# A change to a kernel

A Trainium2 kernel in Tile. Each change is traced through the code before it is run; then its result is given, and at the end why.

## The inputs

From the reference program:

~~~python
D_MODEL = 1024
BATCH = 1
SEQ = 256
DEPTH = 2
CHUNK = 64
WINDOW = 128
WIN_CHUNKS = WINDOW // CHUNK
BAND = (WIN_CHUNKS + 1) * CHUNK
HEAD_DIM = 64
ATTN_WIDTH = D_MODEL // 2
N_Q_HEADS = ATTN_WIDTH // HEAD_DIM
N_KV_HEADS = N_Q_HEADS // 4
KV_WIDTH = N_KV_HEADS * HEAD_DIM
LRU_WIDTH = D_MODEL
LRU_BLOCKS = 16
LRU_BLOCK = LRU_WIDTH // LRU_BLOCKS
CONV_WIDTH = 4
LRU_C = 8.0
N_MEM = 256
MEM_HEADS = 4
MEM_WIDTH = D_MODEL // 2
MEM_HEAD_DIM = MEM_WIDTH // MEM_HEADS
N_BRANCH = 3
D_FF = 11 * D_MODEL // 4
EPS = 1e-6
IN_WIDTH = ATTN_WIDTH + 2 * KV_WIDTH + 2 * LRU_WIDTH + MEM_WIDTH + N_BRANCH * D_MODEL
DEPTH_2 = 1
ATT_PATTERNS = ((128, 1), (512, 4), (2048, 16))
N_ATT_GROUPS = 3
HEADS_PER_GROUP = 4
ATT_HEADS = N_ATT_GROUPS * HEADS_PER_GROUP
ATT_WIDTH = ATT_HEADS * HEAD_DIM
ATT_OUT_WIDTH = HEADS_PER_GROUP * HEAD_DIM
REL_BUCKETS = 32
REL_MAX_DIST = 2048
RWKV_HEADS = 8
RWKV_HEAD_DIM = 64
RWKV_WIDTH = RWKV_HEADS * RWKV_HEAD_DIM
DECAY_LORA = 64
def setup_inputs(seed=0):
    out = dict(first_inputs(seed))
    for name, value in second_inputs(seed + 1).items():
        if name != "x":
            out[name + "_2"] = value
    return out
def setup_inputs(seed=0):
    import zlib
    import numpy as np
    out = dict(_drawn_inputs(seed))
    spreads = {}
    factors = {'attn_sinks': 3.327,
     'lru_ba': 4.538,
     'lru_bx': 3.173,
     'mem_norm': 2.995,
     'q_norm_gain_2': 8.0,
     'k_norm_gain_2': 8.0,
     'rwkv_w_up_2': 2.938,
     'rwkv_ln_b_2': 4.74,
     'b_group_router_2': 23.426,
     'rwkv_a0_2': 2.764,
     'b_expert_router_2': 3.284}
    for name, (base, spread) in spreads.items():
        noise = np.random.default_rng([zlib.crc32(name.encode()), seed]).standard_normal(out[name].shape)
        drawn = base * np.exp(spread * noise) if base else spread * noise
        out[name] = jnp.asarray(drawn.astype(out[name].dtype))
    for name, factor in factors.items():
        out[name] = (out[name] * factor).astype(out[name].dtype)
    return out
~~~

## The kernel

This version passes the check below. Parts that the changes do not touch are left out, as marked.

~~~python
import math
from contextlib import ExitStack
import numpy as np
import concourse.bass as bass, concourse.tile as tile
from concourse import mybir
F32=mybir.dt.float32; F32R=mybir.dt.float32r
AF=mybir.ActivationFunctionType; ALU=mybir.AluOpType; AX=mybir.AxisListType
PSUM=bass.MemoryType.PSUM
P=128
D=1024
def fm(a):
    return np.ascontiguousarray(np.asarray(a).reshape(-1,128).T)
def tiles(W):
    K,N=W.shape
    return W.reshape(K//128,128,N//128,128).transpose(2,0,1,3)
# ... lines 16 to 52 left out
    def add(s,name,a):
        s.at[name]=(s.n,s.n+a.shape[1]); s.n+=a.shape[1]; s.parts.append(np.ascontiguousarray(a,dtype=np.float32) if a.dtype!=np.float32 else a)
# ... lines 55 to 79 left out
    T=lambda a: np.ascontiguousarray(np.asarray(a)[0].T.reshape(8,128,256).transpose(1,0,2))
# ... lines 81 to 94 left out
class Stream:
    def __init__(s,c,dram): s.c=c; s.dram=dram; s.pos=0; s.reached=None; s.turns=None
    def begin(s,h):
        if h==0: s.raw=s.c.ring.tile([P,2048],F32,tag="ring",name="raw")
        s.c.nc.sync.dma_start(out=s.raw[:,h*1024:h*1024+1024],in_=s.dram[0][:,h*1024:h*1024+1024])
    def _load(s):
        c=s.c; nc=c.nc; i=s.pos
        if i and i%16==0:
            with c.tc.high_priority() if i>16 else ExitStack():
                s.raw=c.ring.tile([P,2048],F32,tag="ring",name="raw")
                s.ins=nc.sync.dma_start(out=s.raw,in_=s.dram[i//16]).ins
        if i%8==0:
            with c.tc.high_priority():
                s.wh=c.wsp.tile([P,1024],F32R,tag="wh",name="wh"); s.wl=c.wsp.tile([P,1024],F32R,tag="wl",name="wl")
                r=s.raw[:,(i%16)*128:(i%16)*128+1024]
                nc.scalar.copy(s.wh,r)
                e=nc.gpsimd if s.turns and s.turns[i//8%len(s.turns)] else nc.vector
                e.tensor_tensor(s.wl,r,s.wh.bitcast(F32),op=ALU.subtract)
            if s.reached: s.reached(s.wh)
    def next(s,n=1):
        s._load()
        o=(s.pos%8)*128; s.pos+=n
        return s.wh[:,o:o+128*n],s.wl[:,o:o+128*n]
W5=[P,512]
def slot(c,tag,shape=None):
    f=c.view[tag]; t=f.pop(0); f.append(t)
    return t if shape==W5 else t.rearrange("p (a b) -> p a b",a=2)
def parts(t): return [t[:,a:a+512] for a in range(0,t.shape[1],512)]
def pst(c,tag,name,shape=None): return c.where["p",tag].tile(shape or [P,2,256],F32,tag=tag,name=name,bufs=c.PT[tag])
def blk(c,tag,name,dt=F32,shape=None):
    if tag in c.view: return slot(c,tag,shape)
    return c.where["b",tag].tile(shape or [P,2,256],dt,tag=tag,name=name,bufs=c.BT[tag])
def bc(r,n=2): return r.unsqueeze(1).to_broadcast([P,n,256])
def flat(t): return t.rearrange("p a b -> p (a b)")
def mm3(c,ps,X,k,start,stop):
    nc=c.nc; XH,XL=X; wh,wl=c.st.next()
    nc.tensor.matmul(ps,wh,XH[k],start=start,stop=False)
    nc.tensor.matmul(ps,wh,XL[k],start=False,stop=False)
    nc.tensor.matmul(ps,wl,XH[k],start=False,stop=stop)
def mmc(c,ps,X,k,start,stop):
    nc=c.nc; wh,wl=c.st.next()
    nc.tensor.matmul(flat(ps),wh,X.cat(k),start=start,stop=False)
    nc.tensor.matmul(ps[:,0,:],wl,X[0][k],start=False,stop=stop)
def gemm_tile(c,K,X,name,o,tag="d"):
# ... lines 139 to 144 stand in the diff
    ps=[pst(c,"d" if j<3 else "a",name) for j in range(len(outs))]
    for k0 in range(0,8,2):
        for j in range(len(outs)):
            for k in (k0,k0+1): mmc(c,ps[j],X,k,k==0,k==7)
    for z,o in zip(ps,outs): both(c,z,o)
def gemm_pair(c,K,X,name="g",n=2,tag="d"):
    ps=pst(c,tag,name)
    for j in range(n):
        for k in range(K): mm3(c,ps[:,j,:],X,k,k==0,k==K-1)
    return ps
def gemm_first(c,X,name,n=4):
    ps=[pst(c,"d" if j<3 else "a",name)[:,0,:] for j in range(n)]
    for k0 in range(0,8,2):
        for j in range(n):
            for k in (k0,k0+1): mm3(c,ps[j],X,k,k==0,k==7)
    return ps
def gemm_last(c,K,X,name):
    ps=[pst(c,"d",name)[:,0,:] for j in range(2)]
    for j in range(2):
        for k in range(K): mm3(c,ps[j],X,k,k==0,k==K-1)
    return ps
def halves(ps,*ts):
    if isinstance(ps,list): return [(ps[i],i,1)+tuple(t[:,i,:] for t in ts) for i in range(len(ps))]
    return [(ps,0,2)+ts]
def scaled(c,t,ps,R):
    for s,i,n,o in halves(ps,t): c.nc.vector.tensor_tensor(o,s,R if n==1 else bc(R),op=ALU.mult)
def add_out(c,t,ps,x,R):
    v=c.nc.vector
    for s,i,n,o,xi in halves(ps,t,x):
        if R is None: v.scalar_tensor_tensor(o,s,0.5,xi,op0=ALU.mult,op1=ALU.add)
        else:
            v.scalar_tensor_tensor(o,s,0.5,R if n==1 else bc(R),op0=ALU.mult,op1=ALU.mult)
            v.tensor_tensor(o,xi,o,op=ALU.add)
C4=[P,2,2,256]
def split_cat(c,x,tag):
    t=blk(c,tag,"hl",F32R,C4)
    c.nc.scalar.copy(t[:,:,0,:],x)
# ... lines 182 to 193 left out
def add_tile(c,t,x,R):
    v=c.nc.vector
    if R is None: v.scalar_tensor_tensor(t,t,0.5,x,op0=ALU.mult,op1=ALU.add)
# ... lines 197 to 199 left out
def split_scaled(c,xs,g,tag):
    nc=c.nc
    H=[];L=[]
    for j,x in enumerate(xs):
        h=blk(c,tag,"xh",F32R); lo=blk(c,tag,"xl",F32R)
        for i in range(2):
            k=2*j+i
            nc.scalar.activation(h[:,i,:],x[:,i,:],AF.Copy,scale=g[:,k:k+1])
            nc.vector.scalar_tensor_tensor(lo[:,i,:],x[:,i,:],g[:,k:k+1],h[:,i,:].bitcast(F32),op0=ALU.mult,op1=ALU.subtract)
        H.append(h);L.append(lo)
    return FMt(H),FMt(L)
def split(c,x,tag):
    nc=c.nc
    h=blk(c,tag,"h",F32R); lo=blk(c,tag,"l",F32R)
    nc.scalar.copy(h,x)
    nc.vector.tensor_tensor(lo,x,h.bitcast(F32),op=ALU.subtract)
    return h,lo
def row_scale(c,xs,eps=1e-6,spread=True):
# ... lines 218 to 226 left out
    ps=pst(c,"r","psn")
# ... lines 228 to 237 left out
    Rb=c.sm.tile([P,256],F32,tag="rb",name="rb",bufs=2)
    nc.vector.tensor_copy(Rb,ps[:,1,:])
    return Rb,rt
def ffn(c,xs,g):
    nc=c.nc
    X=scaled_cat(c,xs,g); Rb,_=row_scale(c,xs)
    T=[]
    for p in range(11):
        t=blk(c,"t","t"); u=blk(c,"t","u")
        if p==0: gemm_begin(c,X,"g",[z[:,i,:] for z in (t,u) for i in range(2)])
        else:
            for i in range(2): gemm_tile(c,8,X,"g",t[:,i,:],"da"[i])
        nc.vector.tensor_tensor(t,t,bc(Rb),op=ALU.mult)
        nc.scalar.activation(t,t,AF.Silu)
        if p:
            for i in range(2): gemm_tile(c,8,X,"u",u[:,i,:],"da"[i])
        nc.vector.tensor_tensor(t,t,u,op=ALU.mult)
        T.append(split_cat(c,t,"hid"))
    X=Cat(T)
    ys=[]
    for p in range(4):
        t=xblk(c)
        for i in range(2):
            gemm_tile(c,22,X,"d",t[:,i,:]); add_tile(c,t[:,i,:],xs[p][:,i,:],Rb)
# ... lines 262 to 278 left out
    T=lambda n: c.kl.tile([P,16],F32,name=n)
# ... lines 280 to 293 left out
def mem_kv(c,l,ins):
# ... lines 295 to 298 left out
    if l==0:
        Rb,rt=row_scale(c,mem)
        c.Rmb=c.kl.tile([P,256],F32,name="Rmb"); nc.vector.tensor_copy(c.Rmb,Rb)
        c.rmt=c.kl.tile([P,2],F32,name="rmt"); nc.vector.tensor_copy(c.rmt,rt)
    X=split_scaled(c,mem,vec(c,('mem_norm',l)),"lru")
    ks=[]
    for p in range(2):
        ps=gemm_pair(c,8,X,"mk")
        k=blk(c,"kv","mk"); scaled(c,k,ps,c.Rmb); ks.append(k)
    ps=[pst(c,"d",f"mv{t}",W5) for t in range(2)]
# ... lines 309 to 316 left out
    for t in range(2):
        v=blk(c,"kv","mv",F32,W5)
        nc.vector.tensor_scalar(v,ps[t],c.rmt[:,t:t+1],None,op0=ALU.mult); vs.append(v)
    return FMt(ks),vs
def lru_gates(c,l,xr,bd):
# ... lines 322 to 324 left out
    for p in range(4):
        o=blk(c,"lru","xc")
        for i in range(2):
            k=2*p+i; x=xr[p]
# ... lines 329 to 332 left out
    hs=[]; ba=vec(c,('lru_ba',l)); bx=vec(c,('lru_bx',l)); A=[];U=[];M=[]
    for p in range(4):
# ... lines 335 to 351 left out
        A.append(tr);U.append(tg);M.append(mu)
    one=c.sm.tile([P,1],F32,tag="one",name="one",bufs=1)
    v.tensor_scalar(one,M[3][:,0,0:1],0.0,1.0,op0=ALU.mult,op1=ALU.add)
    for mu in M: nc.scalar.activation(mu,mu,AF.Sqrt,bias=one)
    for a,tg,mu in zip(A,U,M):
# ... lines 357 to 361 left out
def win_attention(c,l,q,k,vT):
# ... lines 363 to 374 left out
        ps=pst(c,"a","ws",W5)
# ... lines 376 to 392 left out
    for ip in range(2):
        po=pst(c,"a","wo")
# ... lines 395 to 405 left out
                nc.tensor.matmul(po[sl,ii,:],vtok[:,0,sl],T[:,0:256],start=True,stop=False)
                nc.tensor.matmul(po[sl,ii,128:256],vtok[:,1,sl],T[:,256:384],start=False,stop=True)
        out.append(split(c,po,"at"))
    return FMt([o[0] for o in out]),FMt([o[1] for o in out])
def mem_attention(c,cq,kv):
    nc=c.nc; v=nc.vector
    k,vs=kv; sc=128.0**-0.5
    den=c.sm.tile([P,4,2],F32,tag="mden",name="mden",bufs=1)
    nm=c.sm.tile([P,4,2],F32,tag="mnm",name="mnm",bufs=1)
    out=[]
    for hp in range(2):
        po=pst(c,"a","mo")
        for hh in range(2):
            h=2*hp+hh
            ps=pst(c,"a","ms")
            for b in range(2):
                nc.tensor.matmul(ps[:,b,:],cq[h][:,b*128:b*128+128],k[h],start=True,stop=True)
            v.tensor_reduce(nm[:,h,:],ps,AX.X,ALU.max)
            v.tensor_scalar(nm[:,h,:],nm[:,h,:],-sc,None,op0=ALU.mult)
            s=blk(c,"at","s")
            for b in range(2):
                nc.scalar.activation(s[:,b,:],ps[:,b,:],AF.Exp,scale=sc,bias=nm[:,h,b:b+1],accum_out=den[:,h,b:b+1])
            v.reciprocal(den[:,h,:],den[:,h,:])
            for b in range(2):
                v.tensor_scalar(s[:,b,:],s[:,b,:],den[:,h,b:b+1],None,op0=ALU.mult)
            pt=pst(c,"a","mpt",[P,2,2,128])
            for kb in range(2):
                for b in range(2): nc.tensor.transpose(pt[:,kb,b,:],s[:,b,kb*128:kb*128+128],c.ident)
            T=blk(c,"at","mT"); nc.scalar.copy(T.rearrange("p a b -> p (a b)"),pt.rearrange("p a b c -> p (a b c)"))
            for kb in range(2):
                nc.tensor.matmul(po[:,hh,:],vs[kb][:,h*128:h*128+128],T[:,kb,:],start=(kb==0),stop=(kb==1))
        out.append(split(c,po,"at"))
    return FMt([o[0] for o in out]),FMt([o[1] for o in out])
def mixer(c,l,xs,ins):
    nc=c.nc; v=nc.vector
    X=scaled_cat(c,xs,vec(c,('mix_norm',l))); Rb,_=row_scale(c,xs)
# ... lines 442 to 461 stand in the diff
        y=blk(c,"g","y")
        for i in range(2): gemm_tile(c,8,X,"yr",y[:,i,:])
        v.tensor_tensor(y,y,bc(Rb),op=ALU.mult)
        z=blk(c,"t","z"); nc.scalar.activation(z,y,AF.Square)
        v.scalar_tensor_tensor(z,z,1/0.044715,y,op0=ALU.add,op1=ALU.mult)
        nc.scalar.activation(z,z,AF.Tanh,scale=0.044715*float(np.sqrt(2/np.pi)))
        v.scalar_tensor_tensor(z,z,1.0,y,op0=ALU.add,op1=ALU.mult)
        v.scalar_tensor_tensor(z,z,0.5,hs[p],op0=ALU.mult,op1=ALU.mult)
        LH.append(split_cat(c,z,"hid"))
    lr=Cat(LH)
    gb=vec(c,('gate_bias',l))
    gt=[]; gtt={}; GT=(0,1,2,3,4,4,5,5,0,1,2,3)
    for p in range(12):
        m=GT[p]
        if m not in gtt: gtt[m]=[blk(c,"hid","gt",F32,C4),0]
        t=gtt[m][0][:,gtt[m][1]]; gtt[m][1]+=1
        for i in range(2): gemm_tile(c,8,X,"gt",t[:,i,:])
        v.tensor_tensor(t,t,bc(Rb),op=ALU.mult)
        for i in range(2): nc.scalar.activation(t[:,i,:],t[:,i,:],AF.Tanh,scale=0.5,bias=gb[:,2*p+i:2*p+i+1])
        gt.append(t)
    MH=[]
# ... lines 483 to 489 stand in the diff
            m=g
        MH.append(split_cat(c,m,"hid"))
    return out_products(c,Cat(MH),xs,[xblk(c) for p in range(4)])
def out_products(c,M,xs,ts):
    gemm_begin(c,M,"wo",[t[:,i,:] for t in ts[:2] for i in range(2)])
    for p in range(4):
        for i in range(2):
            if p>1: gemm_tile(c,8,M,"wo",ts[p][:,i,:])
            add_tile(c,ts[p][:,i,:],xs[p][:,i,:],None)
    return ts
CB={"X":4,"t":4,"n":3}; CP={"d":3}
LB={"hid":11,"g":8,"lru":12,"at":9,"kv":4}; LP={"a":3,"r":2}
NX=6; NRING=2; NW=3
def pools(c,ex):
    tc=c.tc
    c.where={}; c.BT={}; c.PT={}
    c.kp=ex.enter_context(tc.tile_pool(name="kp",bufs=1))
    c.xp=ex.enter_context(tc.tile_pool(name="xp",bufs=1,reuse_waits="tile"))
    c.ep=ex.enter_context(tc.tile_pool(name="ep",bufs=1,reuse_waits="tile"))
    c.view={"x":parts(c.xp.tile([P,2048],F32,tag="xa",name="xa"))+parts(c.xp.tile([P,1024],F32,tag="xb",name="xb"))}
    c.ring=ex.enter_context(tc.tile_pool(name="ring",bufs=NRING))
    c.dr=ex.enter_context(tc.tile_pool(name="dr",bufs=1,space=bass.MemoryType.DRAM))
def phase(c,ex,name,BT,PT):
    tc=c.tc
    c.sm=ex.enter_context(tc.tile_pool(name="sm"+name,bufs=2,reuse_waits="tile"))
    c.kl=ex.enter_context(tc.tile_pool(name="kl"+name,bufs=1,reuse_waits="tile"))
    if BT: blocks(c,ex,name,BT)
    if PT: banks(c,ex,name,PT)
def banks(c,ex,name,PT):
    c.PT.update(PT)
    p=ex.enter_context(c.tc.tile_pool(name="ps"+name,bufs=1,space=PSUM,reuse_waits="tile"))
    for t in PT: c.where["p",t]=p
def blocks(c,ex,name,BT,side="left"):
    c.BT.update(BT)
    b=ex.enter_context(c.tc.tile_pool(name="blk"+name,bufs=1,side=side,reuse_waits="tile"))
    for t in BT: c.where["b",t]=b
def xblk(c,name="x",shape=None): return slot(c,"x",shape)
def layers(c,ins):
# ... lines 528 to 535 left out
    for l in range(c.nl):
# ... lines 537 to 540 left out
        c.kv=mem_kv(c,l,ins)
# ... lines 542 to 546 left out
    I=lambda n: np.asarray(inp[n+'_2'][0])
# ... lines 548 to 572 left out
    I=lambda n: np.asarray(inp[n+'_2'])
# ... lines 574 to 584 left out
    same=(s//32==t//32)
# ... lines 586 to 595 left out
RB={"rw":20,"hc":1}; AB={"A0":1,"A1":1,"A2":1,"A3":1}; HP={"r":3,"a":2}
# ... lines 597 to 605 left out
    ps=pst(c,"r","psn")
# ... lines 607 to 624 left out
    return R[1],R[0],r[:,2:4]
def hyb_consts(c,ins):
    nc=c.nc; v=nc.vector
    c.hc=blk(c,"hc","hc",F32,[P,1026]); nc.scalar.dma_start(out=c.hc,in_=ins['hc'])
    c.H={n:c.hc[:,a:b] for n,(a,b) in HC.items()}
    T=lambda n,w: c.kp.tile([P,w],F32,name=n)
    c.gfg1=T("gfg1",8); v.tensor_tensor(c.gfg1,vec(c,'final_norm'),vec(c,'norm1'),op=ALU.mult)
    c.omu=T("omu",15); v.tensor_scalar(c.omu,vec(c,'mu'),-1.0,1.0,op0=ALU.mult,op1=ALU.add)
    c.hw0=T("hw0",4); v.tensor_scalar(c.hw0,vec(c,'w0'),0.5,None,op0=ALU.mult)
    c.ha0=T("ha0",4); v.tensor_scalar(c.ha0,vec(c,'a0'),0.5,None,op0=ALU.mult)
    c.ka2=vec(c,'k_a')
    c.oka=T("oka",4); v.tensor_scalar(c.oka,c.ka2,-1.0,1.0,op0=ALU.mult,op1=ALU.add)
    c.qkg=T("qkg",3); v.scalar_tensor_tensor(c.qkg,vec(c,'qg'),0.125,vec(c,'kg'),op0=ALU.mult,op1=ALU.mult)
    c.mh16=T("mh16",16); v.memset(c.mh16,-0.5)
def bias_rows_out(c,ins):
    nc=c.nc
    a=blk(c,"t","btab",F32,W5); o=blk(c,"t","boh",F32,W5)
    nc.scalar.dma_start(out=a[:32,:12],in_=ins['btab']); nc.scalar.dma_start(out=a[32:35,:12],in_=ins['sel'])
    nc.scalar.dma_start(out=o[:35,:384],in_=ins['boh'])
    ps=pst(c,"r","psb",W5)
    nc.tensor.matmul(ps[:12,:384],a[:35,:12],o[:35,:384],start=True,stop=True)
    r=blk(c,"t","brow",F32,W5); nc.scalar.copy(r[:12,:384],ps[:12,:384])
    d=c.dr.tile([P,12,384],F32,name="dbias")
    e=c.dr.tile([1,12,384],F32,name="drow")
    nc.scalar.dma_start(out=e.rearrange("a h u -> h (a u)"),in_=r[:12,:384])
    nc.scalar.dma_start(out=d.rearrange("q h u -> q (h u)"),in_=e.rearrange("a h u -> a (h u)").to_broadcast([P,12*384]))
    return d
def bias_block(c,d,j):
    b=blk(c,"bias","bias")
    src=bass.AP(tensor=d.tensor,offset=d.offset+127+2*j*384,ap=[[12*384-1,128],[384,2],[1,256]])
    c.nc.scalar.dma_start(out=b,in_=src)
    return b
def rwkv(c,X,Rb,lw,gu,gu2,ins):
    nc=c.nc; v=nc.vector; H=c.H
    B=lambda n,shape=None: blk(c,"rw",n,F32,shape)
    T=lambda n,shape=None: blk(c,"t",n,F32,shape)
    B8=lambda n: c.r8.tile([P,4,4,128],F32,tag="u",name=n)
# ... lines 662 to 677 stand in the diff
        v.tensor_scalar(t,t,0.5,0.5,op0=ALU.mult,op1=ALU.add)
    ld=[];ta=[];gg=[]; bk=B8("bk")
    cD=-0.5*math.exp(-0.5)
    for p in range(2):
        ps=pst(c,"r","lo"); t=B("ld")
        for i in range(2):
            k=2*p+i; sl=slice(k*128,k*128+128)
            nc.tensor.matmul(ps[:,i,:],lw[:64,sl],lo[:64,0,:],start=True,stop=True)
            nc.scalar.activation(t[:,i,:],ps[:,i,:],AF.Tanh,scale=0.5,bias=c.hw0[:,k:k+1])
        v.tensor_scalar(t,t,cD,cD,op0=ALU.mult,op1=ALU.add); ld.append(t)
        ps=pst(c,"r","lo"); t=part(bk,p)
        for i in range(2):
            k=2*p+i; sl=slice(k*128,k*128+128)
            nc.tensor.matmul(ps[:,i,:],lw[64:128,sl],lo[64:128,0,:],start=True,stop=True)
            nc.scalar.activation(t[:,i,:],ps[:,i,:],AF.Tanh,scale=0.5,bias=c.ha0[:,k:k+1])
        v.tensor_scalar(t,t,0.5,0.5,op0=ALU.mult,op1=ALU.add); ta.append(t)
        ps=pst(c,"r","lo"); t=B("gg")
        for i in range(2):
            k=2*p+i; sl=slice(k*128,k*128+128)
            nc.tensor.matmul(ps[:,i,:],gu[:,sl],lo[:,1,:],start=True,stop=False)
            nc.tensor.matmul(ps[:,i,:],gu2[:32,sl],lo2[:32,0,:],start=False,stop=True)
        nc.scalar.copy(t,ps); gg.append(t)
    Pc=[];iP=[]; r8=B8("cv")
    for p in range(2):
        cs=part(r8,p); v.tensor_tensor_scan(flat(cs),H['rs'],flat(ld[p]),0.0,op0=ALU.mult,op1=ALU.add)
        nc.scalar.activation(ld[p],cs,AF.Exp); nc.scalar.activation(cs,cs,AF.Exp,scale=-1.0)
        Pc.append(ld[p]); iP.append(cs)
    pe=c.sm.tile([P,8,4],F32,tag="pe",name="pe",bufs=1)
    for p in range(2):
        v.tensor_copy(pe[:,:,2*p:2*p+2].rearrange("p n i -> p i n"),Pc[p][:,:,31::32])
    kkc=vec(c,'k_k'); k=[]
    rs=c.sm.tile([P,2,2,4],F32,tag="krs",name="krs",bufs=1)
    for p in range(2):
        k.append(mix(7+2*p,tag="a",o=part(bk,2+p)))
        ps=pst(c,"r","kss",W5)
        sq=T("ksq")
        for i in range(2): nc.scalar.activation(sq[:,i,:],k[p][:,i,:],AF.Square,scale=kkc[:,2*p+i:2*p+i+1])
# ... lines 715 to 721 left out
    r=[mix(3+2*p) for p in range(2)]; vv=[mix(11+2*p,o=part(r8,2+p)) for p in range(2)]
# ... lines 723 to 726 left out
        ps=pst(c,"r","kb")
# ... lines 728 to 747 left out
    def tok(get,put,by=None):
        for g in range(2):
            ps=pst(c,"r","tk",W5)
            for i in range(4):
                a=get(i)[:,g*128:g*128+128]; b=ps[:,i*128:i*128+128]
                if by is None: nc.tensor.transpose(b,a,c.ident)
# ... lines 754 to 761 left out
        ps=pst(c,"r","bo")
# ... lines 763 to 769 left out
    L=c.u8.tile([P,16,128],F32,tag="big",name="LT")
    RB={};ZI={};OV=[]; r8=B8("RB")
# ... lines 772 to 800 left out
    bt=[];kt=[]
    tok(lambda i: be[i//2][:,i%2,:],keep(bt,"bt")); tok(lambda i: ka[i//2][:,i%2,:],keep(kt,"kt"))
# ... lines 803 to 806 left out
    TT=c.u8.tile([P,16,128],F32,tag="big",name="TT"); nc.gpsimd.memset(TT,0.0)
# ... lines 808 to 818 left out
    yield
    YZ={}; bk=B8("YZ")
    for g in range(2):
        for j in range(2):
# ... lines 823 to 825 left out
            if not (g and j): yield
    c.un.free("LT")
    S=[None]; WC=[]; Qs={}
    def step(m):
        g,b=m//4,m%4; rows=slice(b*32,b*32+32)
        ps=pst(c,"r","wc",[P,2,4,64])
        for i in range(4):
            for j in range(2):
                h=2*i+j; hf=slice(j*64,j*64+64); cs=slice(h*64,h*64+64); y=YZ[g,j]
                if m: nc.tensor.matmul(ps[hf,0,i,:],y[rows,i,64:128],bt[g][rows,cs],start=True,stop=True)
                nc.tensor.matmul(ps[hf,1,i,:],kt[g][rows,cs],vt[g][rows,cs],start=True,stop=False)
# ... lines 837 to 849 left out
    on=[]
    rv=c.sm.tile([P,2,8],F32,tag="grv",name="grv",bufs=1)
    def reads(g):
        ps=pst(c,"r","qt",[P,4,128]); t=B("QT",[P,4,128]); tk=slice(g*128,g*128+128)
# ... lines 854 to 857 left out
            ps=pst(c,"r","ry",[P,4,64])
            for i in range(4): nc.tensor.matmul(ps[:,i,:],RB[g,j][:,i,:],YZ[g,j][:,i,0:64],start=True,stop=True)
            v.tensor_tensor(OV[g][:,j],OV[g][:,j],ps,op=ALU.add)
        Qs[g]=t
    def outputs(g):
        Q=Qs[g]
        o=OV[g]; sq=B("osq",[P,2,4,64]); o2=B("o2",[P,4,2,64])
        for j in range(2):
            ps=pst(c,"r","oo",[P,4,64]); hf=slice(j*64,j*64+64)
            if g==0: v.memset(ps[0:32],0.0)
            for b in range(g==0,4):
                for i in range(4):
                    nc.tensor.matmul(ps[b*32:b*32+32,i,:],Q[hf,i,b*32:b*32+32],S[4*g+b][hf,i,:],start=True,stop=True)
            v.tensor_tensor(o[:,j],o[:,j],ps,op=ALU.add)
            w=rv[:,g,4*j:4*j+4]
            nc.scalar.activation(sq[:,j].rearrange("p a b -> p (a b)"),o[:,j].rearrange("p a b -> p (a b)"),AF.Square)
            v.tensor_reduce(w,sq[:,j],AX.X,ALU.add)
            v.tensor_scalar(w,w,1/64,64e-5,op0=ALU.mult,op1=ALU.add)
            nc.gpsimd.tensor_tensor(w,w,c.mh16[:,:4],op=ALU.pow)
        for j in range(2): v.tensor_tensor(o2[:,:,j,:],o[:,j],rv[:,g,4*j:4*j+4].unsqueeze(2).to_broadcast([P,4,64]),op=ALU.mult)
        on.append(o2)
    for x in ((step,0),(step,1),(step,2),(advance,1),(step,3),(advance,2),(reads,0),(step,4),(advance,3),(outputs,0),(reads,1),(step,5),(advance,4),(step,6),(advance,5),(advance,6),(outputs,1)):
        x[0](x[1])
        if x==(reads,1): c.un.free("RB")
        if x==(step,6): c.un.free("YZ")
        yield
    OH=[];OL=[]
    for p in range(2):
        ps=pst(c,"r","ot")
        for i in range(2):
            for g in range(2):
                nc.tensor.transpose(ps[:,i,g*128:g*128+128],on[g][:,2*p+i].rearrange("p a b -> p (a b)"),c.ident)
        o=B("of"); v.tensor_tensor(o,ps,gg[p],op=ALU.mult); v.tensor_tensor(o,o,bon[p],op=ALU.add)
        h,lo_=split(c,o,"t"); OH.append(h);OL.append(lo_)
    c.rw=FMt(OH),FMt(OL)
def hyb_attention(c,X,Rb,rt,db):
    nc=c.nc; v=nc.vector; H=c.H
# ... lines 895 to 901 stand in the diff
                for i in range(2):
                    nc.tensor.matmul(ss[:,g,2*i:2*i+2],sq[:,i,g*128:g*128+128],H['b2'],start=True,stop=True)
            v.tensor_scalar(r[:,p],ss,1/64,1e-6,op0=ALU.mult,op1=ALU.add)
            nc.gpsimd.tensor_tensor(r[:,p],r[:,p],c.mh16[:,:8].rearrange("p (a b) -> p a b",a=2),op=ALU.pow)
        return out,r
    k,rk=qk("hk")
    for p in range(3):
        e=blk(c,"T","rke").rearrange("p a (b d) -> p a b d",d=64)
        v.tensor_copy(e,rk[:,p].unsqueeze(3).to_broadcast([P,2,4,64]))
        ps=pst(c,"a","kb")
        for i in range(2):
            for g in range(2):
                nc.tensor.matmul(ps[:,i,g*128:g*128+128],e[:,g,2*i:2*i+2,:].rearrange("p a b -> p (a b)"),c.ident,start=True,stop=True)
        v.scalar_tensor_tensor(k[p],k[p],c.qkg[:,p:p+1],ps,op0=ALU.mult,op1=ALU.mult)
    q,rq=qk("hq")
    vt=[]; v2=blk(c,"hv","hvt"); c.st.turns=T2
    for n,w in ((4,512),(2,256)):
        ps=[pst(c,"d",f"hv{t}",[P,w]) for t in range(2)]
        for kk in range(8):
            wh,wl=c.st.next(n)
            for t in range(2):
                xh,xl=X[0][kk][:,t*128:t*128+128],X[1][kk][:,t*128:t*128+128]
                nc.tensor.matmul(ps[t],xh,wh,start=(kk==0),stop=False)
                nc.tensor.matmul(ps[t],xh,wl,start=False,stop=False)
                nc.tensor.matmul(ps[t],xl,wh,start=False,stop=(kk==7))
        for t in range(2):
            o=blk(c,"hv","hvt",F32,W5) if n==4 else v2[:,t,:]
            v.tensor_scalar(o,ps[t],rt[:,t:t+1],None,op0=ALU.mult); vt.append(o)
    V=lambda t,h: vt[t][:,h*64:h*64+64] if h<8 else vt[2+t][:,(h-8)*64:(h-8)*64+64]
    mx=c.sm.tile([P,4,9],F32,tag="hmx",name="hmx",bufs=1); nm=c.sm.tile([P,4,2],F32,tag="hnm",name="hnm",bufs=1)
    den=c.sm.tile([P,4,2,3],F32,tag="hden",name="hden",bufs=1); rd=c.sm.tile([P,4,2],F32,tag="hrd",name="hrd",bufs=1)
    o=c.xp.tile([P,1024],F32R,tag="xb",name="o").rearrange("p (n a b) -> p n a b",n=2,a=2); oh,ol=o[:,0],o[:,1]
    yield
    Bs={}; Ss={}; Ts={}
    def scores(j):
        jp,jj=j//2,j%2; hf=slice(jj*64,jj*64+64); S=Ss[j]=[]
        if jj==0: Bs[jp]=[bias_block(c,db,2*g+jp) for g in range(3)]
        for g in range(3):
            h=4*g+j; qt=q[h//4][hf,(h//2)%2,:]; kt=k[h//4][hf,(h//2)%2,:]
            ps=pst(c,"a","hs",W5)
            nc.tensor.matmul(ps[:,0:256],qt[:,128:256],kt,start=True,stop=True)
            nc.tensor.matmul(ps[:,256:384],qt[:,0:128],kt[:,0:128],start=True,stop=True)
# ... lines 944 to 947 left out
            S.append(s)
        m3=mx[:,j,:].rearrange("p (g a) -> p g a",a=3)
        v.tensor_reduce(nm[:,j,0:1],m3[:,:,2:3].rearrange("p g a -> p a g"),AX.X,ALU.max,negate=True)
        v.tensor_reduce(nm[:,j,1:2],m3[:,:,0:2],AX.XY,ALU.max,negate=True)
    def softmax(j):
        S=Ss[j]
        for g in range(3):
            nc.scalar.activation(S[g][:,0:256],S[g][:,0:256],AF.Exp,bias=nm[:,j,1:2],accum_out=den[:,j,1,g:g+1])
            nc.scalar.activation(S[g][:,256:384],S[g][:,256:384],AF.Exp,bias=nm[:,j,0:1],accum_out=den[:,j,0,g:g+1])
        v.tensor_reduce(rd[:,j,:],den[:,j,:,:],AX.X,ALU.add)
        v.reciprocal(rd[:,j,:],rd[:,j,:])
        for s in S:
            v.tensor_scalar(s[:,0:256],s[:,0:256],rd[:,j,1:2],None,op0=ALU.mult)
            v.tensor_scalar(s[:,256:384],s[:,256:384],rd[:,j,0:1],None,op0=ALU.mult)
    def turn(j):
        TT=Ts[j]=[]
        for s in Ss[j]:
            pt=pst(c,"a","hpt",W5)
            for d,sr in enumerate((2,0,1)): nc.tensor.transpose(pt[:,d*128:d*128+128],s[:,sr*128:sr*128+128],c.ident)
            t=blk(c,"T","hT",F32,W5); nc.scalar.copy(t[:,:384],pt[:,:384]); TT.append(t)
    def read(j):
        jp,jj=j//2,j%2; hf=slice(jj*64,jj*64+64)
        po=pst(c,"a","ho",[P,256])
        for g in range(3):
            h=4*g+j; t=Ts[j][g]
            if g<2: nc.tensor.matmul(po[hf,:],V(0,h),t[:,0:256],start=(g==0),stop=False)
            nc.tensor.matmul(po[hf,128:256],V(1,h),t[:,256:384],start=False,stop=False)
            if g==2: nc.tensor.matmul(po[hf,:],V(0,h),t[:,0:256],start=False,stop=True)
        nc.scalar.copy(oh[hf,jp,:],po[hf,:]); v.tensor_tensor(ol[hf,jp,:],po[hf,:],oh[hf,jp,:].bitcast(F32),op=ALU.subtract)
    for x in ((scores,0),(softmax,0),(scores,1),(turn,0),(softmax,1),(read,0),(scores,2),(turn,1),(softmax,2),(read,1),(scores,3),(turn,2),(softmax,3),(read,2),(turn,3),(read,3)):
        x[0](x[1])
        if x==(softmax,3): c.un.free("scores")
        yield
    c.at=FMt([oh]),FMt([ol])
def gates(c,X,Rb,gt):
    nc=c.nc
# ... lines 984 to 994 stand in the diff
    nc=c.nc; v=nc.vector
    gf=vec(c,'final_norm'); c.st.turns=T1
    X=scaled_cat(c,xs,c.gfg1)
    Rf,Rb,rt=final_scale(c,xs,gf)
    x1=[]
    for p in range(4):
        t=xs[p]
        for i in range(2): v.scalar_tensor_tensor(t[:,i,:],xs[p][:,i,:],gf[:,2*p+i:2*p+i+1],Rf,op0=ALU.mult,op1=ALU.mult)
        x1.append(t)
    lu=c.u8.tile([P,4,512],F32,tag="g0",name="lu"); lw,gu,gu2=[lu[:,i,:] for i in range(3)]
    nc.scalar.dma_start(out=lw,in_=ins['lw']); nc.scalar.dma_start(out=gu,in_=ins['gu'][:128]); nc.scalar.dma_start(out=gu2[:32],in_=ins['gu'][128:160])
    db=c.db
    rw=rwkv(c,X,Rb,lw,gu,gu2,ins); next(rw)
    at=hyb_attention(c,X,Rb,rt,db); next(at)
    gt=[]; gg=gates(c,X,Rb,gt)
    parts={'r':rw,'a':at,'g':gg}; end={'r':rwk,'a':att,'g':lambda: None}
    for x in ORDER+'a'*99+'r'*99+'g'*99:
        if x in parts and next(parts[x],1): parts.pop(x); end[x]()
    return x1,gt
def hybrid_out(c,xs):
    nc=c.nc; v=nc.vector; x1,gt=xs
    at,rw=c.at,c.rw
    MH=[]
    for b,(K,Y) in enumerate(((2,at),(4,rw))):
        for p in range(4):
            ps=gemm_pair(c,K,Y,"br"); g=gt[b*4+p]
            v.scalar_tensor_tensor(g,g,1.0,ps,op0=ALU.add,op1=ALU.mult)
            if b:
# ... lines 1023 to 1032 stand in the diff
CAP=32
THR=CAP
def host_moe(v,inp):
    I=lambda n: np.asarray(inp[n+'_2'][0])
    wr=np.concatenate([I('w_group_router'),I('w_expert_router')],1)
    v.add('rb',rows(np.concatenate([I('b_group_router'),I('b_expert_router')])))
    wr=np.ascontiguousarray(wr.reshape(8,128,36).transpose(1,0,2))
    s=np.arange(128)
    tri=(s[:,None]<s[None]).astype(np.float32)
    c4=np.broadcast_to((99-np.arange(8)).astype(np.float32),(128,8))
    io=np.broadcast_to(np.where(np.arange(CAP)<THR,np.arange(CAP)+1,-7).astype(np.float32),(128,CAP))
    g=I('w_expert_gate').reshape(8,4,2,4,128,512); u=I('w_expert_up').reshape(8,4,2,4,128,512)
    d=I('w_expert_down').reshape(8,4,4,128,2,512)
    we=np.empty((8,3,2,4,128,2048),np.float32)
    for m,a in enumerate((g,u)): we[:,m]=a.transpose(0,2,1,4,3,5).reshape(8,2,4,128,2048)
    we[:,2]=d.transpose(0,4,1,3,2,5).reshape(8,2,4,128,2048)
    return {'wr':wr,'mc':np.ascontiguousarray(np.concatenate([tri,c4,io],1)),'we':we}
def moe_consts(c,ins):
    nc=c.nc
    c.wr=c.kp.tile([P,8,36],F32,name="wr"); nc.sync.dma_start(out=c.wr,in_=ins['wr'])
    nc.vector.tensor_tensor(c.wr,c.wr,vec(c,'norm2').unsqueeze(2).to_broadcast([P,8,36]),op=ALU.mult)
    c.mc=c.kp.tile([P,136+CAP],F32,name="mc"); nc.sync.dma_start(out=c.mc,in_=ins['mc'])
INORDER=mybir.DependencyInfo(mybir.DependencyClass.NoSync,mybir.DependencyReason.DATA)
class Units:
    def __init__(s,c,ex,ins): c.un=s; s.c=c; s.ex=ex; s.ins=ins; s.i=0; s.got=[]; s.two=[]; s.at=[]; s.big=None; s.gap=[]; s.prev=None; s.once=[]
    def pool(s,name,bufs=1): return s.ex.enter_context(s.c.tc.tile_pool(name=name,bufs=bufs,reuse_waits="tile")),"u"
    def add(s,*p):
        s.at.append(p)
    def load(s,after=None):
        c=s.c; nc=c.nc; i=s.i; s.i+=1; first=i<len(s.at)
        kept=[p for p in s.at if not any(p is o for o in s.once)]; n=i if first else (i-len(s.at))%len(kept); p=s.at[i] if first else kept[n]; again=i==len(s.at)
        w=s.ins['we'][i//24,i%24//8,i%8//4,i%4]; last=i>=176 and i%8>3; H=(0,1024)
        def tile(x,n):
            b=c.BT.get(x[1])
            return x[0].tile([P,n],F32,tag=x[1],name="unit",**({"bufs":b} if b else {}))
        with c.tc.high_priority():
            if again:
                q=s.big; z=[[(q[k],w[:,k*512:k*512+512])] for k in range(4)]
            elif len(p)==4:
                q=[tile(x,512) for x in p]; z=[[(q[k],w[:,k*512:k*512+512])] for k in range(4)]
                if after is not None:
                    for x in q: nc.gpsimd.tensor_copy(x[:1,:1],after[:1,:1].bitcast(F32))
            else:
                if len(p)==1: r=tile(p[0],2048); t=[r[:,a:a+1024] for a in H]; z=[[(r,w)]]
                else: t=[tile(x,1024) for x in p]; z=None
                if after is not None:
                    for x in ([r] if z else t): nc.gpsimd.tensor_copy(x[:1,:1],after[:1,:1].bitcast(F32))
                if z is None or last: z=[[(x,w[:,a:a+1024])] for x,a in zip(t,H)]
                q=[x[:,a:a+512] for x in t for a in (0,512)]
                if n==0: s.big=q
            if last:
                s.two.append([sum(z[:len(z)//2],[]),sum(z[len(z)//2:],[])])
                z=[sum(x,[]) for x in zip(*s.two)] if i%4==3 else []
                if i%4==3: s.two=[]
            for x in z:
                for d,src in x:
                    k=nc.sync.dma_start(out=d,in_=src).ins
                    b=s.prev if not first else c.st.ins if i==0 else None
                    if b is not None: c.tc.add_manual_dep(k,b.name,INORDER)
                    s.prev=k
        return q
    def ahead(s,n,after=None):
        for _ in range(n): s.got.append(s.load(after))
    def more(s,*p): s.add(*p); s.ahead(1)
    def free(s,name):
        c=s.c; A=lambda t: (c.where["b",t],t)
        if name=="LT": s.more((c.u8,"big"))
        if name=="scores": s.more(A("A0")); s.more(A("A1"))
        if name in ("RB","YZ"): s.more((c.r8,"u"))
        if name=="at": s.more(A("A2")); s.gap.append(0)
        if name=="rw":
            s.rest=[s.pool(f"u{i}") for i in range(NRW)]; s.gap.append(0)
        if len(s.gap)==2:
            s.gap=[]
            B=lambda t: [(c.where["b",t],t)]*4
            for p in [A("A3")]+s.rest: s.add(p)
            s.add(*B("t")); s.once.append(s.at[-1])
            for p in [(c.u8,"g0"),(c.u8,"g1")]+[(c.ring,"ring")]*NRING: s.add(p)
            s.add((c.xp,"xb"),s.pool("gap")); s.add(*[(c.wsp,"wh")]*2); s.add((c.xp,"xa")); s.add(*B("X")[:2]); s.once.append(s.at[-1])
            st=c.st; end=-(-st.dram.shape[0]*16//8)
            def reached(w):
                k=st.pos//8-end+len(PACE)
                if k>=0: s.ahead(PACE[k],w)
            c.st.reached=reached
    def next(s): return s.got.pop(0) if s.got else s.load()
def onehot(c,m,o):
    b=c.W[0].rearrange("p (o t a b) -> p o t a b",o=2,t=2,a=8)[:,o%2]
    for t in range(2):
        m.last=c.nc.vector.tensor_tensor(b[:,t],m.q[:,t,8*o:8*o+8].unsqueeze(2).to_broadcast([P,8,CAP]),m.io.unsqueeze(1).to_broadcast([P,8,CAP]),op=ALU.is_equal).ins
    return [b[:,t].rearrange("p a b -> p (a b)") for t in range(2)]
def route(c,xs,ins):
    nc=c.nc; v=nc.vector; m=Ctx()
    tri=c.mc[:,:128]; c8=c.mc[:,128:136]; m.io=c.mc[:,136:]
    K=lambda n,*s: c.kp.tile([P,2]+list(s),F32,name="m"+n)
    pl=[pst(c,"a","rl",[P,36]) for t in range(2)]; pn=[pst(c,"r","psn",[P,1]) for t in range(2)]
    m.H=[]; X=[]
    for p,x in enumerate(xs):
        sq=blk(c,"n","sq")
        if p<3: nc.scalar.activation(sq,x,AF.Square)
        else:
            for i in range(2): nc.scalar.activation(sq[:,i,:],x[:,i,:],AF.Square)
        if p==0: ac=sq
        elif p<3: nc.gpsimd.tensor_tensor(ac,ac,sq,op=ALU.add)
        for i in range(2):
            k=2*p+i
            for t in range(2): nc.tensor.matmul(pl[t],x[:,i,t*128:t*128+128],c.wr[:,k,:],start=(k==0),stop=(k==7))
        if p==2: nc.gpsimd.tensor_tensor(ac[:,0,:],ac[:,0,:],ac[:,1,:],op=ALU.add)
        if p==3:
            for i,z in enumerate((ac[:,0,:],sq[:,0,:],sq[:,1,:])):
                for t in range(2): nc.tensor.matmul(pn[t],z[:,t*128:t*128+128],c.ones[:,:1],start=(i==0),stop=(i==2))
        if p%2==0: h=blk(c,"X","H",F32,[P,4,256])
        m.H+=[h[:,p%2*2:p%2*2+2,:]]; X.append(x)
    for p,x in enumerate(X):
        ps=pst(c,"r","ht")
        for t in range(2):
            for i in range(2): nc.tensor.transpose(ps[:,t,i*128:i*128+128],x[:,i,t*128:t*128+128],c.ident)
        nc.scalar.copy(m.H[p],ps)
    c.W=[c.wsp.tile([P,1024],F32R if i==0 else F32,tag="wl" if i else "wh",name=f"W{i}") for i in range(4)]
    ar=blk(c,"n","route",F32,W5); at=[0]
    def T(n,*s):
        w=2*int(np.prod(s)); b=at[0]; at[0]+=w; o=ar[:,b:b+w]; assert b+w<=512
        return o if not s else o.rearrange("p (t a) -> p t a",t=2) if len(s)==1 else o.rearrange("p (t a b) -> p t a b",t=2,a=s[0])
    rt=K("rt"); m.rt=rt
# ... lines 1156 to 1173 left out
    A=K("A",4,8); v.tensor_tensor(A,w1,w2,op=ALU.add); v.tensor_tensor(A,A,b8(goh),op=ALU.mult)
# ... lines 1175 to 1178 left out
    q=K("q",32); m.q=q
    v.scalar_tensor_tensor(q,pp,1.0,A,op0=ALU.add,op1=ALU.mult)
    m.OH=onehot(c,m,0)
    with c.tc.issue_after(m.last): gate_values(c,m,T,K,el,gl,f1,f2,w1,w2,gm,goh,b8,rt)
    return m
def gate_values(c,m,T,K,el,gl,f1,f2,w1,w2,gm,goh,b8,rt):
# ... lines 1185 to 1201 left out
    sm=T("sm"); v.tensor_tensor(sm,pr1,pr2,op=ALU.add); v.reciprocal(sm,sm)
# ... lines 1203 to 1205 left out
    G=K("G",32); g4=G.rearrange("p t (g e) -> p t g e",g=4)
    v.tensor_tensor(g4,w1,w2,op=ALU.add); v.tensor_tensor(g4,g4,b8(goh),op=ALU.mult); m.G=G
    m.G5=K("G5",8,5); v.tensor_copy(m.G5[:,:,:,0:4],G.rearrange("p t (r e) -> p t r e",e=4)); v.tensor_copy(m.G5[:,:,:,4:5],rt.unsqueeze(2).unsqueeze(3).to_broadcast([P,2,8,1]))
# ... lines 1209 to 1213 left out
    ps=pst(c,"a","fx",W5); nc.tensor.transpose(ps[:1,:128],fx[:,0:1],c.ident)
    v.tensor_reduce(fx[:1,1:2],ps[:1,:128],AX.X,ALU.max)
    m.fi=c.kp.tile([1,1],mybir.dt.int32,name="fi"); v.tensor_scalar(m.fi,fx[:1,1:2],THR+0.5,None,op0=ALU.is_ge)
def moe(c,m,ins,out):
    nc=c.nc; v=nc.vector
    q=m.q; G5=m.G5; rt=m.rt; g32=vec(c,'norm2'); io=m.io; acc=[]; H=m.H; mt=m
    def overflow(acc):
        over=nc.values_load(mt.fi,min_val=0,max_val=1)
        c.view["x"]=parts(c.xp.tile([P,2048],F32,tag="xa",name="oxa"))
        with c.tc.If(over>0):
# ... lines 1224 to 1232 left out
            with c.tc.For_i(0,8,1) as r:
                ge=c.sm.tile([P,2,1,4],F32,tag="oge",name="oge",bufs=1)
                nc.sync.dma_start(out=ge,in_=mt.dG[:,:,bass.ds(r,1),:])
                for e in range(4):
                    hs=[]
                    gu=[[None]*2,[None]*2]
                    for m in range(2):
                        for t in range(2): gu[m][t]=pst(c,"d" if t else "y","ogu",[P,512])
                        for h in range(2):
                            w=c.ring.tile([P,2048],F32,tag="ring",name="raw"); nc.sync.dma_start(out=w,in_=ins['we'][bass.ds(r,1),m,h,e].rearrange("a p n -> p (a n)"))
# ... lines 1243 to 1252 left out
                    for n in range(2):
                        w=c.ring.tile([P,2048],F32,tag="ring",name="raw"); nc.sync.dma_start(out=w,in_=ins['we'][bass.ds(r,1),2,n,e].rearrange("a p n -> p (a n)"))
# ... lines 1255 to 1267 left out
    for o in range(4):
        if o<3: after=onehot(c,mt,o+1)
        for j in range(2):
            qd=2*o+j; cs=slice(j*128,j*128+128)
            gu=[]
            def half(m):
                ps=pst(c,"d","gu",[P,512])
                for h in range(2):
                    W=[c.un.next() for e in range(4)]
# ... lines 1277 to 1298 left out
            for n in range(2):
                y=pst(c,"y","y",[P,512])
                W=[c.un.next() for e in range(4)]
# ... lines 1302 to 1329 left out
def body(tc,v,ins,out,dbg=None):
    with ExitStack() as ex:
# ... lines 1332 to 1339 left out
        c.u8=ex.enter_context(tc.tile_pool(name="u8",bufs=1,reuse_waits="tile"))
# ... lines 1341 to 1343 left out
        rw=ExitStack(); blocks(c,rw,"rw",RB)
        blocks(c,ex,"at",AB,"right")
        A=sum([parts(blk(c,f"A{i}",f"A{i}",F32,[P,2048])) for i in range(4)],[])
        c.view.update(qk=A[:6],bias=A[6:8]+A[11:12],hv=A[8:11],T=A[12:])
        def att(): u.free("at")
        def rwk(): rw.close(); u.free("rw")
# ... lines 1350 to 1354 left out
def kernel(**inputs):
# ... lines 1356 to 1360 left out
    ins={k:nc.dram_tensor("in_"+k,a.shape,mybir.dt.from_np(a.dtype),kind="ExternalInput").ap() for k,a in h.items()}
# ... lines 1362 to 1366 left out
~~~

## The check

Each version is built for the chip and then run in the instruction-level simulator with its race detector on. The run must end, and the outputs must be finite and agree with the reference within bounds. A version can fail by a data race, a semaphore race, a deadlock, NaN or inf, wrong values, a read of memory that it has not written, or a refusal by the build. The simulator fills memory that was never written with NaN and refuses most reads of bytes that still belong to an earlier tile. Tile gives a tile its slot at its first write; tiles of one tag take their slots in the order in which the code first writes them, while other ready work may be reordered; a deadlock over slots is found when the kernel is built.

## Change 1, to the kernel above

~~~diff
--- before.py
+++ after.py
@@ -139,6 +139,8 @@
     ps=pst(c,tag,name)
     for k in range(K): mmc(c,ps,X,k,k==0,k==K-1)
     both(c,ps,o)
+def pair_of(c,X,name,t):
+    for i in range(2): gemm_tile(c,8,X,name,t[:,i,:])
 def both(c,ps,o):
     c.nc.scalar.copy(o,ps[:,1,:]); c.nc.vector.tensor_tensor(o,ps[:,0,:],o,op=ALU.add)
 def gemm_begin(c,X,name,outs):
@@ -442,20 +444,21 @@
     bd=[]
     for j in range(4):
         b=blk(c,"lru","bd",F32,W5); nc.scalar.dma_start(out=b,in_=ins['bd'][l][:,j*512:j*512+512]); bd.append(b)
-    xr=[]
-    w=gemm_first(c,X,"xr")
+    xr=[blk(c,"g","xr") for p in range(4)]
+    gemm_begin(c,X,"xr",[t[:,i,:] for t in xr[:2] for i in range(2)])
     for p in range(4):
-        ps=gemm_pair(c,8,X,"xr",tag="da"[p==2]) if p>1 else w[2*p:2*p+2]
-        t=blk(c,"g","xr"); scaled(c,t,ps,Rb); xr.append(t)
+        if p>1:
+            for i in range(2): gemm_tile(c,8,X,"xr",xr[p][:,i,:],"da"[p==2])
+        v.tensor_tensor(xr[p],xr[p],bc(Rb),op=ALU.mult)
     hs=lru_gates(c,l,xr,bd)
     q=[]
     for p in range(2):
-        ps=gemm_pair(c,8,X,"q"); t=blk(c,"g","q"); v.scalar_tensor_tensor(t,ps,0.125,bc(Rb),op0=ALU.mult,op1=ALU.mult); q.append(t)
-    ps=gemm_pair(c,8,X,"kv"); kt=blk(c,"g","kv"); scaled(c,kt,ps,Rb)
+        t=blk(c,"g","q"); pair_of(c,X,"q",t); v.scalar_tensor_tensor(t,t,0.125,bc(Rb),op0=ALU.mult,op1=ALU.mult); q.append(t)
+    kt=blk(c,"g","kv"); pair_of(c,X,"kv",kt); v.tensor_tensor(kt,kt,bc(Rb),op=ALU.mult)
     at=win_attention(c,l,FMt(q),kt[:,0,:],kt[:,1,:])
     cq=[]
     for p in range(2):
-        ps=gemm_pair(c,8,X,"cq"); t=blk(c,"g","cq"); scaled(c,t,ps,Rb); cq.append(t)
+        t=blk(c,"g","cq"); pair_of(c,X,"cq",t); v.tensor_tensor(t,t,bc(Rb),op=ALU.mult); cq.append(t)
     me=mem_attention(c,FMt(cq),c.kv)
     LH=[]
     for p in range(4):
@@ -483,7 +486,8 @@
     for p in range(4):
         m=None
         for b,(K,Y) in enumerate(((4,at),(4,me),(8,lr))):
-            ps=gemm_pair(c,K,Y,"br")
+            if b<2: ps=gemm_pair(c,K,Y,"br")
+            else: ps=blk(c,"t","br"); pair_of(c,Y,"br",ps)
             g=gt[(0,2,1)[b]*4+p]
             v.scalar_tensor_tensor(g,g,1.0,ps,op0=ALU.add,op1=ALU.mult)
             if m is not None: v.tensor_tensor(g,g,m,op=ALU.add)
@@ -662,16 +666,17 @@
     part=lambda t,i: t[:,i].rearrange("p a b -> p (a b)").rearrange("p (a b) -> p a b",a=2)
     mu=vec(c,'mu')
     def mix(j,n=2,ps=None,tag="d",o=None):
-        t=T("pf")
-        if ps: scaled(c,t,ps,Rb)
-        else:
-            ps=gemm_pair(c,8,X,"rw",n,tag); v.tensor_tensor(t[:,:n,:],ps[:,:n,:],bc(Rb,n),op=ALU.mult)
+        t=ps
+        if t is None:
+            t=T("pf")
+            for i in range(n): gemm_tile(c,8,X,"rw",t[:,i,:],tag)
+        v.tensor_tensor(t[:,:n,:],t[:,:n,:],bc(Rb,n),op=ALU.mult)
         if o is None: o=B("pm")
         for i in range(n):
             nc.scalar.activation(o[:,i,:],t[:,i,:],AF.Copy,scale=c.omu[:,j+i:j+i+1])
             v.scalar_tensor_tensor(o[:,i,1:],t[:,i,:255],mu[:,j+i:j+i+1],o[:,i,1:],op0=ALU.mult,op1=ALU.add)
         return o
-    w=gemm_first(c,X,"rw",3); lo=mix(0,2,w[:2]); lo2=mix(2,1,w[2:3])
+    w=[T("pf") for i in range(2)]; gemm_begin(c,X,"rw",[w[0][:,0,:],w[0][:,1,:],w[1][:,0,:]]); lo=mix(0,2,w[0]); lo2=mix(2,1,w[1])
     nc.scalar.activation(lo[:64,0,:],lo[:64,0,:],AF.Tanh)
     for t in (lo[:,1,:],lo2[:32,0,:]):
         nc.scalar.activation(t,t,AF.Tanh,scale=0.5)
@@ -895,7 +900,7 @@
     def qk(name):
         out=[]; r=c.sm.tile([P,3,2,4],F32,tag="qrs"+name,name="qrs",bufs=1)
         for p in range(3):
-            ps=gemm_pair(c,8,X,name); t=blk(c,"qk",name); scaled(c,t,ps,Rb); out.append(t)
+            t=blk(c,"qk",name); pair_of(c,X,name,t); v.tensor_tensor(t,t,bc(Rb),op=ALU.mult); out.append(t)
             sq=blk(c,"n","sq"); nc.scalar.activation(sq,t,AF.Square)
             ss=pst(c,"a","qss",[P,2,4])
             for g in range(2):
@@ -984,11 +989,11 @@
     for p in range(8):
         if p%4==0: g8=c.u8.tile([P,4,2,256],F32,tag=f"g{p//4}",name="gt")
         if p==NP: c.st.turns=None
-        ps=pst(c,"d","gt")
+        t=g8[:,p%4]
         for j in range(2):
-            for k in range(8): mm3(c,ps[:,j,:],X,k,k==0,k==7)
+            gemm_tile(c,8,X,"gt",t[:,j,:])
             if j==0: yield
-        t=g8[:,p%4]; scaled(c,t,ps,Rb)
+        nc.vector.tensor_tensor(t,t,bc(Rb),op=ALU.mult)
         nc.scalar.activation(t,t,AF.Tanh,scale=0.5); gt.append(t)
         yield
 def hybrid_in(c,xs,ins,att,rwk):
@@ -1023,10 +1028,13 @@
                 v.tensor_tensor(g,g,gt[p],op=ALU.add)
                 MH.append(split_cat(c,g,"X"))
     M=Cat(MH)
-    w=gemm_first(c,M,"wo")
+    o=[blk(c,"t","wo") for p in range(4)]
+    gemm_begin(c,M,"wo",[t[:,i,:] for t in o[:2] for i in range(2)])
     for p in range(4):
-        ps=w[2*p:2*p+2] if p<2 else gemm_last(c,8,M,"wo") if p==3 else gemm_pair(c,8,M,"wo")
-        t=x1[p]; add_out(c,t,ps,t,None); yield t
+        if p>1: pair_of(c,M,"wo",o[p])
+        t=x1[p]
+        for i in range(2): nc.vector.scalar_tensor_tensor(t[:,i,:],o[p][:,i,:],0.5,t[:,i,:],op0=ALU.mult,op1=ALU.add)
+        yield t
 MP={"y":2,"a":3}
 NRW=6
 PACE=[0, 0, 0, 0, 1, 2, 0, 0, 0, 0, 0, 0, 1, 1, 1, 0, 0, 1, 0, 0, 0, 4, 2, 0]
~~~

### Trace

1. The hunks, in order.
 - Helper `pair_of`: two `gemm_tile` calls into the halves of an SBUF tile.
 - Mixer `xr`, `q`, `kv`, `cq`: products go through `mmc` and `both` into "g" tiles, then are scaled in place. PSUM tags "d" and "a" as before.
 - Mixer `br`, b=2: the product goes to a new "t" tile.
 - `mix` in `rwkv`: "t" tiles `pf`; `w` becomes two "t" tiles.
 - `qk`: the product goes into the "qk" slot.
 - `gates`: each half is written straight into `g8` (u8 tags g0, g1).
 - `hybrid_out`: four new "t" tiles `o`, filled by `gemm_begin` and `pair_of`; the residual add reads them from SBUF.

2. Arithmetic. `mmc` puts wh·XH in `ps[:,0,:]` and wh·XL in `ps[:,1,:]` with one 512-column matmul. That is 2 KiB, one bank, as the Trainium skill's PSUM page limits a matmul. `wl`·XH is then added into half 0. The `start` matmul covers the whole bank and comes first, so the bits it clears are only this group's. `both` writes ps[1] to `o`, then adds ps[0]: the same three products as `mm3`. The VectorE add has one PSUM input and one SBUF input, within the PSUM page's limit of one PSUM tensor.

3. Does every new operand have `cat`? The mixer's X comes from `scaled_cat`; `lr=Cat(LH)`; the hybrid's X comes from `scaled_cat`; `M=Cat(MH)`. The FMt operands `at` and `me` stay on `gemm_pair` through `if b<2`. Closed.

4. Weight order. `gemm_first` and `gemm_begin` both loop k0, then j, then k in (k0,k0+1). `gemm_pair`, `gemm_last` and two `gemm_tile` calls all go half by half, k from 0 to 7. `gates` still yields after j=0, having taken 8 weights. The stream is read identically.

5. Mixer slots. The "g" tiles that the change touches are first written as xr0, xr1, xr2, xr3, q0, q1, kt, cq0, cq1, the order they had before. PSUM choice: `"da"[p==2]` gives "a" for p=2 and "d" for p=3, also as before. The `br` tile is read by the next VectorE line and its slot returns, so four "t" slots serve four trips. Its three SBUF operands all start at partition 0, so no quadrant mismatch arises.

6. `mix`. `w[0]` has both halves written and `w[1]` only half 0. `lo2=mix(2,1,w[1])` scales `t[:,:1,:]` and reads only i=0, so no unwritten byte is read. Later calls pass no `ps` and allocate `pf`, which is consumed within the call. Does an early `pf` stick? Its last readers are the activation and the VectorE op just after it, so it frees. Closed for the printed callers.

7. `gates`. `g8` under tag g0 is now first written after j=0 instead of after j=1. The earlier tile of g0 is `lu`; its readers (lw, gu, gu2 matmuls) are traced in `next(rw)`, before the gates generator starts. The early write waits only on them. Closed. `qk` fully writes its slot before `Square` reads it. Closed.

8. `hybrid_out`: who else uses "t"? At entry the four slots (`CB` gives t:4) hold the h and l tiles of `split(c,o,"t")` for p=0,1, which is `c.rw`. Their last reads are the b=1 products, traced before `wo`, so o[0] can get a slot. The second user is `s.add(*B("t"))`: one weight unit made of four "t" tiles, `B=lambda t: [(c.where["b",t],t)]*4`. Question: is that unit first written before or after all of `o`?

9. Stream position. Hybrid weights by the printed loops:
 - rwkv: 24 for `w`, then 32 each for k, r and v, giving 120.
 - attention: 48+48 for k and q, 32+16 for values, giving 144.
 - gates: 8·16=128.
 - branches: 4·2·2+4·2·4=48.
 - wo: 8·8=64.

 The total is 504. Taking a separate stream padded to 16, dram has 32 rows and `end`=64. `reached` computes k=pos//8−64+24. Output products run from pos 440 to 503: `gemm_begin` 440 to 471, p=2 472 to 487, p=3 488 to 503. So k=15 at 440, k=21 at 488, k=22 at 496.

10. Which unit is loaded at k=21? The printed `more` calls add and load one each, leaving nothing pending. At the gap the adds are A3, six `rest` pools (`NRW=6`), then the "t" unit as eighth, then g0, g1, the ring and so on. `PACE` sums: k=4 gives 1, k=5 gives 3, k=12, 13 and 14 give 6, k=17 gives 7, k=21 adds 4. The first seven loads take A3 and u0 to u5. The eighth, the "t" unit, is the first load at k=21. Lines 1341 to 1354 could hold another `add`, but up to three extra pending entries would still leave the unit in the k=21 batch (loads 8 to 11).

11. Order at k=21. `_load` at pos 488 runs inside the first `mmc` of `pair_of(c,M,"wo",o[3])`. It calls `reached`, then `ahead`, which writes all four unit tiles: `nc.gpsimd.tensor_copy(x[:1,:1],after...)` and then the DMAs. Only after eight `mmc` calls does `both` first write o[3][:,0,:]. The `blk` call made earlier at the top reserves nothing, because the slot is given at first write. First-write order in tag "t" is o0, o1, o2, unit x0 to x3, o3.

12. Slots. o0, o1, o2 take three and x0 takes the fourth. x1, x2, x3 take the slots of o0, o1, o2 once the residual adds read them. o[3] then needs a slot held by the unit. The unit is released only after `moe` multiplies with it, through `W=[c.un.next() ...]`. `moe` needs `m.q` and `m.H`, and `route` sums its logits over `x1[3]`, which needs o[3]. The wait is circular.

13. Does stream padding change this? If the total were a whole number of rows, k=21 would fall at the third load from the end, 24 weights before it, in p=2's second half. o[3] is still unwritten there. In the code before, `wo` went from PSUM straight to x1 and held no "t" slot, so the same unit met only `c.rw`, already consumed.

14. Forecast: the arithmetic, weight order and other buffers close. The "t" unit loaded before o[3]'s first write closes a slot cycle, which does not depend on the schedule because first writes in one tag follow code order. The build should find the deadlock. The remaining doubt is the left-out initial unit list, which could move the "t" unit later than k=21.

Verdict before the run: it deadlocks (chance of passing: 10 in 100).

### Result

The version deadlocked.

~~~text
DeadlockException: Deadlock detected!
Tile unit_15703 (needed by I-15704, InstDMACopy from kernel.py::1097) is waiting for a slot of tag 'xa' of pool 'xp' (bufs=1); all of that tag's slots are held by xa_64.
Tile wo_15173 (needed by I-15392, InstTensorCopy from kernel.py::145) is waiting for a slot of tag 't' of pool 'blkc' (bufs=4); all of that tag's slots are held by unit_15364, unit_15365, unit_15366, unit_15367.
If the tiles on a line above must be live at the same time, raise bufs= for their tag or give some of them another tag.
  line 1371, in kernel: with tile.TileContext(nc,schedule_with_timeline_sim=True) as tc:
~~~

## Trying a fix

Steps 10 to 12 found it: wo_15173, likely `o[3]`, needs a "t" slot in I-15392, the copy in `both`, while unit_15364 to unit_15367 hold all four. unit_15703 waiting for xa_64 follows. Output tiles must be first written before that unit; reusing two supplies this.

~~~diff
--- before.py
+++ after.py
@@ -1029,5 +1029,5 @@
                 MH.append(split_cat(c,g,"X"))
     M=Cat(MH)
-    o=[blk(c,"t","wo") for p in range(4)]
+    o=[blk(c,"t","wo") for p in range(2)]*2
     gemm_begin(c,M,"wo",[t[:,i,:] for t in o[:2] for i in range(2)])
     for p in range(4):
~~~

Both tiles are first written by `gemm_begin`, before the unit's likely load, so p=2 and p=3 need no new slot. Each rewrite waits only for the earlier residual add. The unit takes two free slots, then the two output slots after the last adds, and nothing in those products needs the unit. The remaining risk is a load earlier than step 10 counts, or another cycle hidden behind this one; both seem unlikely. Chance of passing: 85 in 100.

The patched version passed the check.

The run confirms that the build orders the program and the check passes; the patched version was not run on a chip. The patch cures the cycle and keeps the change, giving up two tiles: `o[2]` and `o[3]` reuse `o[0]` and `o[1]`. "waits only for the earlier residual add" is false: each copy also waits for its product in `ps`. Nor is "must" strict: adding from PSUM into `x1` for `p>1` would do too.

## Why change 1 failed

The rule given under "The check" decides it: tiles of one tag get their slots in the code order of their first writes, so a tile written after the "t" unit cannot overtake it, and here the unit's readers in `moe` depend on that tile. Before the change `wo` was added from PSUM straight into `x1`, so no output product asked for a "t" slot.

On a chip. The build stops while the instructions are being ordered, so no program exists and nothing reaches a chip.

The trace in hindsight. Steps 11 and 12 decided it, and they hold: the unit's four first writes precede o[3]'s.

Step 10 is false in "is the first load at k=21". Four copies and four DMAs after `unit_15367` reach 15375, and sixteen matmuls reach 15391, just below I-15392, so the unit was likely the fourth load of that batch, three loads later than step 10 counts. The printed code does not say why. Left-out lines may have added three units that were still pending, and then "The first seven loads take A3 and u0 to u5" is false too. Or `reached`, which is set once both "at" and "rw" are freed, was set after k=5, and then the three loads that step 10 counts at k=4 and k=5 were not made. Either way the unit stays in the k=21 batch, so the conclusion stands.

Step 7 is false in "waits only on them": the copy into `g8` also waits for its product in `ps`. Nothing turns on it.

Step 9 took the padded stream as an assumption. The failing run settles step 14's doubt: the unit was not moved past o[3]'s first write. The patched version passes with the unit's place in the list and `PACE` unchanged.

To carry over. When a change adds a tile to a tag that other code, such as a prefetcher, also claims, list the tag's first writes in code order against its `bufs`. The build deadlocks if all the slots end up held by tiles written earlier whose last readers depend on the new tile. An earlier first write, reuse of a tile, enough slots or another tag removes that wait.
